# A change to a kernel

A Trainium2 kernel in raw Bass. Each change is traced through the code before it is run; then its result is given, and at the end why.

## The inputs

From the reference program:

~~~python
D_MODEL = 2048
BATCH = 1
SEQ = 256
DEPTH = 1
MIX_WIDTH = D_MODEL
GROUP_WIDTH = MIX_WIDTH // 4
HEAD_DIM = 128
N_HEADS_PER_MIXER = GROUP_WIDTH // HEAD_DIM
CHUNK = 128
SHORT_CONV = 3
CONFORMER_CONV = 31
POOL_WINDOWS = (2, 4, 8, 16)
POOL_GROUP = GROUP_WIDTH // len(POOL_WINDOWS)
D_FF = ((8 * D_MODEL // 3 + 255) // 256) * 256
PLE_DIM = 256
EPS = 1e-6
A_COLS = 2 * GROUP_WIDTH
B_COLS = 3 * GROUP_WIDTH
C_COLS = 2 * GROUP_WIDTH
D_COLS = GROUP_WIDTH
IN_COLS = A_COLS + B_COLS + C_COLS + D_COLS
N_MIXERS = 4
N_SWA = (DEPTH + 3) // N_MIXERS
N_RWKV = (DEPTH + 2) // N_MIXERS
N_MLSTM = (DEPTH + 1) // N_MIXERS
N_FOX = DEPTH // N_MIXERS
SWA_HEAD_DIM = 64
SWA_HEADS = D_MODEL // SWA_HEAD_DIM
SWA_KV_HEADS = SWA_HEADS // 8
SWA_GROUP = SWA_HEADS // SWA_KV_HEADS
SWA_WIDTH = SWA_HEADS * SWA_HEAD_DIM
SWA_KV_WIDTH = SWA_KV_HEADS * SWA_HEAD_DIM
SWA_IN = 2 * SWA_WIDTH + 2 * SWA_KV_WIDTH
SWA_WINDOW = 128
SWA_BLOCK = 128
REL_BUCKETS = 32
RWKV_N_MIX = 6
def setup_inputs(seed=0):
    out = dict(first_inputs(seed))
    for name, value in second_inputs(seed + 1).items():
        if name != "x":
            out[name + "_2"] = value
    return out
def setup_inputs(seed=0):
    import zlib
    import numpy as np
    out = dict(_drawn_inputs(seed))
    spreads = {}
    factors = {'sgu_ln_g': 5.931,
     'sgu_ln_b': 8.0,
     'sgu_b': 4.144,
     'cf_conv_b': 4.358,
     'cf_ln_g': 3.477,
     'cf_ln_b': 8.0,
     'norm_ple_g': 7.846,
     'rel_bias_2': 2.821,
     'swa_norm_2': 4.48,
     'swa_q_gain_2': 8.0,
     'swa_k_gain_2': 8.0,
     'swa_sinks_2': 32.509}
    for name, (base, spread) in spreads.items():
        noise = np.random.default_rng([zlib.crc32(name.encode()), seed]).standard_normal(out[name].shape)
        drawn = base * np.exp(spread * noise) if base else spread * noise
        out[name] = __import__('jax').numpy.asarray(drawn.astype(out[name].dtype))
    for name, factor in factors.items():
        out[name] = (out[name] * factor).astype(out[name].dtype)
    return out
~~~

## The kernel

This version passes the check below. Parts that the changes do not touch are left out, as marked.

~~~python
import numpy as np
from contextlib import ExitStack
import concourse.bass as bass
import concourse.mybir as mybir
F32 = mybir.dt.float32
F32R = mybir.dt.float32r
ALU = mybir.AluOpType
ACT = mybir.ActivationFunctionType
AX = mybir.AxisListType.X
P = 128
D = 2048
S = 256
T = S // P
CW = 512
NG = D // CW
KT = D // P
CK = 2
# ... lines 18 to 22 left out
HD = 64
HG = 8
# ... lines 25 to 34 left out
PAIR_UNIT, DOWN_UNIT = [], []
for _m in range(PAIRS):
    PAIR_UNIT.append(len(UNITS))
    UNITS += [(8, "d" if _m else "a"), (8, "d")]
    if _m in (3, 7, 10):
        DOWN_UNIT.append(len(UNITS))
        UNITS += [(2 * (_m % 4 + 1), "d")] * 4
# ... lines 42 to 44 left out
UNITS += [(8, "a")] * 9
SO_UNIT = len(UNITS)
UNITS += [(8, "d")] * 4
START = [sum(n for n, _ in UNITS[:u]) for u in range(len(UNITS) + 1)]
CHUNKS = START[-1]
PROJ_UNIT, OUT_UNIT = 8, 12
WOVEN = [(0, c) for c in range(6)] + [(1, c) for c in range(6)] + [(0, 6), (0, 7), (1, 6), (1, 7)]
# ... lines 52 to 63 stand in the diff
        m = next((m for m in range(1, PAIRS) if START[PAIR_UNIT[m]] == s), None)
        if m is None:
            order.append(("n", s, s))
            s += 1
            continue
        for p in PLAN:
            if p[0] == "n":
                order.append(("n", s + RAW_PLAN.index(p), None))
            else:
                order.append((p[0], s + RAW_PLAN.index(("g", p[1])), s + RAW_PLAN.index(("u", p[1]))))
# ... lines 74 to 76 left out
OWN = {}
# ... lines 78 to 82 left out
        OWN[_b] = LAST_READ[_b] = _v
    if _kind == "t":
        LAST_READ[_b] = _v
    if _kind == "s":
        LAST_READ[_a] = _v
QUADS = sorted({(_a, _b) for _kind, _a, _b in SPLITS if _kind == "g"})
PAIR_SPLIT = [OWN[START[u]] for u in PAIR_UNIT]
# ... lines 90 to 96 stand in the diff
LAST_CHUNK[DOWN_UNIT[2]] = OWN[START[DOWN_UNIT[2]] + 9] + 1
LAST_CHUNK[PLE_UNIT] = OWN[START[PLE_UNIT] + 13] + 1
LAST_CHUNK[SO_UNIT] = OWN[START[SO_UNIT] + 13] + 1
HALVES = "d" + "fx" + "xx" * 3 + "d" + "dx" + "aa" + "xx" + "dd" + "aa" + "xx"
H_MIX, H_X, H_VEC, H_INIT, H_PZ, H_PO, H_CB, H_CN, H_OA = 0, 1, 9, 10, 12, 14, 16, 18, 20
M_HC, M_SC, M_BG = range(3)
H_SWA = len(HALVES)
# ... lines 104 to 138 left out
def build(nc, x, p, norm_mix_g, w_in, sgu_ln_g, sgu_ln_b, sgu_w, sgu_b, sc_conv_w, cf_conv_w,
# ... lines 140 to 151 left out
    with ExitStack() as ctx:
        def sb(name, shape, dt=F32):
            return ctx.enter_context(nc.sbuf_tensor(name, shape, dt))
        def bank(name):
            return ctx.enter_context(nc.psum_tensor(name, [P, 512], F32))
        def sem(name):
            return ctx.enter_context(nc.semaphore(name))
        w_raw = sb("w_raw", [P, RAW, CK, CW])
        w_hi = sb("w_hi", [P, SPL, CK, CW], F32R)
        w_lo = sb("w_lo", [P, SPL, CK, CW], F32R)
        with ExitStack() as first:
            yh, yl = (first.enter_context(nc.sbuf_tensor(n, [P, KT, S], F32R)) for n in ("yh", "yl"))
        with ExitStack() as second:
            third_bias = second.enter_context(nc.sbuf_tensor("third_bias", [P, D], F32))
            prob = [second.enter_context(nc.sbuf_tensor(f"prob{i}", [P, 1024], F32)) for i in range(2)]
            other_bias = second.enter_context(nc.sbuf_tensor("other_bias", [P, D], F32))
            prob += [second.enter_context(nc.sbuf_tensor(f"prob{i}", [P, 1024], F32)) for i in range(2, 4)]
        oh, ol = sb("oh", [P, KT, S], F32R), sb("ol", [P, KT, S], F32R)
        hh, hl = sb("hh", [P, KT, S], F32R), sb("hl", [P, KT, S], F32R)
# ... lines 171 to 181 stand in the diff
        def feat(i):
            return tile[i][:].rearrange("p (k n) -> p k n", k=4)
        ident = sb("ident", [P, P])
        vec = sb("vec", [P, 114])
        cw = sb("cw", [P, TAPS * 4])
        gfs = sb("gfs", [P, KT])
        gqk = sb("gqk", [P, 1])
        sinks = sb("sinks", [P, 32])
        neg_sinks = sb("neg_sinks", [P, 32])
        rcount = sb("rcount", [P, 4, 16])
        first16 = sb("first16", [P, 4, 16])
        minus_half = sb("minus_half", [P, 16])
        ssq = sb("ssq", [P, 4, T, NG])
        ssq_x1 = sb("ssq_x1", [P, T])
        ms = sb("ms", [P, 12, 16])
        eps_ms = sb("eps_ms", [P, 12, 16])
        rs = sb("rs", [P, 12, 16])
        rr = sb("rr", [P, T])
        st = sb("st", [P, 8, 6])
        mv = sb("mv", [P, 8, 2])
        cst = sb("cst", [P, T, 6])
        cmv = sb("cmv", [P, T, 2])
        smx = sb("smx", [P, 12, 8])
        negm = sb("negm", [P, 12, 8])
        ssink = sb("ssink", [P, 12, 8])
        ssum = sb("ssum", [P, 12, 8])
        rden = sb("rden", [P, 12, 8])
# ... lines 209 to 211 left out
        acc_pair = [ctx.enter_context(nc.psum_tensor(f"acc{i}", [P, T, CW], F32)) for i in range(2)]
        acc = [[acc_pair[i][:, t] for t in range(T)] for i in range(2)]
        tp = [bank(f"tp{i}") for i in range(2)]
        sp = [bank(f"sp{i}") for i in range(2)]
# ... lines 216 to 225 left out
        used = sem("used")
        left = {"a": sem("left_act"), "d": sem("left_dve")}
# ... lines 228 to 275 left out
        y_sums = sem("y_sums")
        y_sums_high = sem("y_sums_high")
        y_sums_low = sem("y_sums_low")
        w_sums = sem("w_sums")
        m1_copied = sem("m1_copied")
        mixed_up = sem("mixed_up")
# ... lines 282 to 284 left out
        def wait_left(eng, u):
            e = UNITS[u][1]
            n = sum(1 for _, o in UNITS[:u + 1] if o == e)
            eng.wait_ge(left[e], n)
        def wait_unit(eng, u):
            eng.wait_ge(used, LAST_CHUNK[u])
        def wait_low(eng, v):
            s = SPLITS[v][1]
            if s in POOL_LOW:
                eng.wait_ge(low_by_pool, POOL_LOW.index(s) + 1)
# ... lines 295 to 336 left out
        def turn_buffers(n):
            if n < T_PLE:
                return tile[2][:], tile[3][:]
            if n < T_K:
                i = 2 * ((n - T_PLE) % 2)
                return tile[2 + i][:], tile[3 + i][:]
            if n == T_K:
                return wide[:, 0, 1024:], wide[:, 0, 1024:]
            i = (n - T_OG) % 2
            return tile[(5, 3)[i]][:], tile[(5, 3)[i]][:]
# ... lines 347 to 360 left out
        block = ctx.enter_context(nc.Block())
        @block.sync
        def _(sp_):
            def load(s, view, k, col):
                if s >= RAW:
                    wait_raw_read(sp_, s - RAW)
                sp_.dma_start(w_raw[:, s % RAW], view[:, bass.ds(k, CK), bass.ds(col, CW)]).then_inc(
# ... lines 368 to 374 left out
            def put(n):
                sp_.wait_ge(blocks_done, n + 1)
                sp_.dma_start(parked[:, :], turn_buffers(n)[0]).then_inc(blocks_out, 16)
# ... lines 378 to 381 left out
            def fetch(n):
                sp_.wait_ge(blocks_out, 16 * (n + 1))
                from_quarters(turn_buffers(n)[1], parked, turned)
# ... lines 385 to 396 left out
            for c in range(8):
                cols = slice(S * c, S * (c + 1))
                sp_.dma_start(resid[:, :, cols], x_v[:, :, cols]).then_inc(x_in[c], 16)
                load(c, win_v, CK * c, CW * IN_ORDER[0])
            for dst, src in small_loads:
                sp_.dma_start(dst, src).then_inc(params_in, 16)
            for u in range(1, 8):
                for c in range(8):
                    load(START[u] + c, win_v, CK * c, CW * IN_ORDER[u])
                    if 8 * u + c in (28, 44, 52):
                        put_mixed((28, 44, 52).index(8 * u + c))
                    if 8 * u + c in (30, 46, 54):
                        fetch_mixed((30, 46, 54).index(8 * u + c))
            for j in range(NG):
                load(START[PROJ_UNIT + j], wpp_v, 0, CW * j)
            for j in range(NG):
                for c in range(8):
                    load(START[OUT_UNIT + j] + c, wout_v, OUT_ROWS[c], CW * j)
                    if j >= 2 and c == 4:
                        move(T_FFN + j - 2)
            def load_pair(m):
# ... lines 418 to 424 stand in the diff
                if n in (4, 12):
                    move(T_FFN + 2 + n // 8)
            for r in range(3):
                for m in range(4 * r, min(4 * r + 4, PAIRS)):
                    if m:
                        load_pair(m)
                for n, (d, c) in enumerate(DOWN if r < 2 else TAIL):
                    load(START[DOWN_UNIT[r]] + n, wd_v, r * KT + CK * c, CW * d)
# ... lines 433 to 436 left out
            for n, (j, c) in enumerate(DOWN):
                load(START[PLE_UNIT] + n, wpg_v, CK * c, CW * j)
# ... lines 439 to 448 left out
            for s in range(BY_ACT[0]):
                v, c = divmod(s, 8)
                load(ATT + s, swi_v, CK * c, CW * SWA_ORDER[v])
# ... lines 452 to 478 left out
            for j in range(NG - 1):
                wait_left(sp_, SO_UNIT + j)
                sp_.dma_start(out_v[:, :, CW * j:CW * (j + 1)], resid[:, :, CW * j:CW * (j + 1)]).then_inc(stored, 16)
            for t in range(T):
                sp_.wait_ge(last_sums, t + 1)
                sp_.dma_start(out_v[:, t, 3 * CW:], resid[:, t, 3 * CW:]).then_inc(stored, 16)
            sp_.wait_ge(stored, 16 * (NG - 1 + T))
        @block.gpsimd
        def _(pool):
# ... lines 488 to 496 left out
            for dst, src in other_loads:
                pool.dma_start(dst, src).then_inc(late_in, 16)
# ... lines 499 to 502 left out
            def rsqrt(k, src, n, scale):
                pool.wait_ge(want, k + 1)
                pool.tensor_scalar(eps_ms[:, k, 0:n], src, scale, EPS, ALU.mult, ALU.add).then_inc(eps_done, 1)
# ... lines 506 to 517 left out
            def load_bias(g):
                src = bass.AP(bias_rows.tensor, g * HG * 3 * P, [[1, P], [3 * P, HG], [1, 2 * P]])
                pool.dma_start(bias_of(g), src).then_inc(bias_tile[g % 3], 16)
            def weights_low(i):
# ... lines 522 to 524 left out
                pool.tensor_tensor(w_lo[:, v % SPL], w_raw[:, s % RAW], w_hi[:, v % SPL].bitcast(F32),
                                   ALU.subtract).then_inc(low_by_pool, 1)
# ... lines 527 to 533 left out
            for g in range(4):
                wait_left(pool, SWA_UNIT + 1 + g)
                pool.tensor_tensor(tile[5][:], tile[1][:], tile[1][:], ALU.mult).then_inc(q_squares, 1)
# ... lines 537 to 548 left out
        def _(act):
            def load(s):
                wait_raw_read(act, s - RAW)
                v, c = divmod(s - ATT, 8)
                col = CW * SWA_ORDER[v]
                act.dma_start(w_raw[:, s % RAW], swi_v[:, CK * c:CK * (c + 1), col:col + CW]).then_inc(raw_in[s % RAW], 16)
            def split(s):
                split_high(OWN[s])
            def split_high(v):
                kind, a, b = SPLITS[v]
                s = b if kind in "ut" else a
                q = QUADS.index((a, b)) if kind != "n" else None
# ... lines 561 to 566 left out
                if v >= SPL:
                    act.wait_ge(used, v - SPL + 1)
                if kind == "u":
                    act.activation(w_hi[:, v % SPL, 1], w_raw[:, s % RAW, 1], ACT.Copy).then_inc(hi_ready, 1)
                else:
                    act.activation(w_hi[:, v % SPL], w_raw[:, s % RAW], ACT.Copy).then_inc(hi_ready, 1)
            def take(u, dst, func, scale):
# ... lines 574 to 577 left out
                last.then_inc(left["a"], 1)
            def high(h, dst, gains=None, halves=2):
                for i in range(halves):
                    wait_half(act, h + i)
                    if gains is None:
                        last = act.activation(dst[:, 2 * i:2 * i + 2], half_tile(h + i), ACT.Copy)
                    else:
                        for k in range(2):
                            last = act.activation(dst[:, 2 * i + k], half_tile(h + i)[:, k], ACT.Copy,
                                                  scale=gains[:, 2 * i + k:2 * i + k + 1])
                    last.then_inc(feat_hi, 1)
            def turned_high(n, dst, gains=None):
# ... lines 590 to 597 stand in the diff
                last.then_inc(turned_hi, 1)
            def ffn_turned_high(j):
                turned_high(T_FFN + j, yh[:, 4 * j:4 * j + 4], vec[:, V_FFN + 4 * j:V_FFN + 4 * j + 4])
            def ple_turned_high(j):
                turned_high(T_PLE + j, yh[:, 4 * j:4 * j + 4], vec[:, V_PLE + 4 * j:V_PLE + 4 * j + 4])
            def swa_turned_high(j):
                turned_high(T_SWA + j, hh[:, 4 * j:4 * j + 4], gfs[:, 4 * j:4 * j + 4])
            def keys():
                act.wait_ge(turned, 64 * (T_K + 1))
                for t in range(T):
                    last = act.activation(quarters(feat(3))[:, :, t], turned_tile(T_K)[:, :, t], ACT.Copy)
                last.then_inc(turned_hi, 1)
            def copy(h, dst, scale=1.0):
                for i in range(2):
                    wait_half(act, h + i)
                    act.activation(dst[:, 512 * i:512 * (i + 1)], tp[(h + i) % 2][:], ACT.Copy,
                                   scale=scale).then_inc(tp_left["a"], 1)
            def copy_mixed(i, dst):
                act.wait_ge(mixed_in, 64 * (i + 1))
                for t in range(T):
                    last = act.activation(quarters(dst)[:, :, t], mixed_tile(i)[:, :, t], ACT.Copy)
                last.then_inc(mix_copied, 1)
            def conv_product(lag):
                n = BY_PRODUCT.index(CONV_CHUNKS[lag])
                if n == 0:
                    act.wait_ge(mix_copied, M_HC + 1)
                if n >= 2:
                    act.wait_ge(conv, 4 * (CONV_CHUNKS.index(BY_PRODUCT[n - 2]) + 1))
                for f in range(4):
                    src, w_, _ = conv_operands(lag, f)
                    last = act.activation(lag_tile[n % 2][:, f, lag:S], src, ACT.Copy, scale=w_)
                last.then_inc(lag_product, 1)
            def square(row, j, junk=6):
                if row or j:
                    act.wait_ge(squares, 8 * row + 2 * j)
                for t in range(T):
                    act.activation(tok(junk)[:, t], resid[:, t, CW * j:CW * (j + 1)], ACT.Square,
# ... lines 635 to 639 left out
            for u in range(8):
                for c in range(8):
                    s = START[u] + c
                    if s == 0:
                        act.wait_ge(raw_in[0], 16)
                        act.activation(w_hi[:, 0, 0], w_raw[:, 0, 0], ACT.Copy).then_inc(w0_half, 1)
                        act.activation(w_hi[:, 0, 1], w_raw[:, 0, 1], ACT.Copy).then_inc(hi_ready, 1)
# ... lines 647 to 655 left out
                    if (u, c) == (1, 5):
                        wait_half(act, H_INIT + 1)
                        act.activation(hh[:, 12:14], half_tile(H_INIT + 1), ACT.Copy).then_inc(feat_hi, 1)
                        act.wait_ge(bias_psum, 1)
                        act.activation(tile[4][0:32, 512:896], sp[0][0:32, 0:384], ACT.Copy).then_inc(bias_sb, 1)
# ... lines 661 to 673 left out
                    if (u, c) == (6, 2):
                        act.wait_ge(gated_conv, 1)
                        act.activation(hh[:, 0:4], feat(5), ACT.Copy).then_inc(mix_hi, 1)
                    if (u, c) == (6, 3):
                        act.wait_ge(mix_blocks, M_SC + 1)
                        take(U_D, tok(3), ACT.Copy, rx)
# ... lines 680 to 691 left out
            take(PROJ_UNIT, wide_v[:, :, 0:CW], ACT.Copy, 1.0)
            for j in range(NG):
                for c in range(8):
                    split(START[OUT_UNIT + j] + c)
                    if j == 0 and c < 3:
                        take(PROJ_UNIT + 1 + c, wide_v[:, :, CW * (c + 1):CW * (c + 2)], ACT.Copy, 1.0)
                    if (j, c) == (0, 1):
                        wait_half_left(act, H_PO + 1)
                        for i in range(2):
                            wait_half(act, H_CN + i)
                            for k in range(2):
                                f = 2 * i + k
                                last = act.activation(feat(6)[:, f], half_tile(H_CN + i)[:, k], ACT.Silu,
# ... lines 705 to 708 left out
                        act.activation(hh[:, 12:16], feat(6), ACT.Copy).then_inc(mix_hi, 1)
                    if (j, c) == (0, 3):
                        high(H_OA, hh[:, 8:12])
                    if j and c == 4:
                        wait_left(act, OUT_UNIT + j - 1)
                        if j == 1:
                            act.wait_ge(mix_ready, 2)
                        square(1, j - 1)
# ... lines 717 to 722 stand in the diff
                    if c == 1:
                        ffn_turned_high(2)
                    if c == 4:
                        wait_left(act, OUT_UNIT + 3)
# ... lines 727 to 736 stand in the diff
            def hidden_high(m):
# ... lines 738 to 745 stand in the diff
                    last = act.activation(tok(0)[:, t], tok(0)[:, t], ACT.Silu, scale=rf[:, t:t + 1])
                last.then_inc(silu_done, 1)
            def pair(m):
                for i in range(len(PLAN)):
                    split_high(PAIR_SPLIT[m] + i)
                    if m % 4 and i == HIGH_AT:
                        hidden_high(m - 1)
                    if i == M1_AT:
                        copy_m1(m)
                    if i == SILU_AT:
# ... lines 756 to 767 left out
            for n in range(len(TAIL)):
# ... lines 769 to 771 left out
                if n in (14, 16, 22):
                    d = (14, 16, 22).index(n)
                    wait_left(act, DOWN_UNIT[2] + d)
                    square(2, d)
                if n in (19, 22):
                    ple_turned_high((19, 22).index(n))
# ... lines 778 to 809 left out
            def keep_output(g, r):
# ... lines 811 to 814 left out
                src = tp[h % 2][:, 0:HD * nh].rearrange("p (q k n) -> p k q n", q=4, n=32)
                act.activation(dst.rearrange("p k (q n) -> p k q n", q=4), src, ACT.Copy).then_inc(tp_left["a"], 1)
            def og_high(g):
                act.wait_ge(og_ready, g + 1)
                q = slice(4 * g, 4 * g + 4)
                act.activation(oh[:, q], out_t[:, q], ACT.Copy).then_inc(turned_hi, 1)
# ... lines 821 to 879 left out
        def _(dve):
# ... lines 881 to 888 left out
            def split_low(v):
# ... lines 890 to 892 left out
                if kind == "u":
                    dve.tensor_tensor(w_lo[:, v % SPL, 1], w_raw[:, s % RAW, 1], w_hi[:, v % SPL, 1].bitcast(F32),
                                      ALU.subtract).then_inc(lo_ready, 1)
                    dve.wait_ge(lo_ready, v + 1)
                    sum_weights(a, b)
                else:
                    dve.tensor_tensor(w_lo[:, v % SPL], w_raw[:, s % RAW], w_hi[:, v % SPL].bitcast(F32),
                                      ALU.subtract).then_inc(lo_ready, 1)
                if v and SPLITS[v - 1][0] == "u":
                    last_sum(*SPLITS[v - 1][1:])
            def sum_weights(a, b):
                q = QUADS.index((a, b))
                g, u = w_raw[:, a % RAW], w_raw[:, b % RAW]
                tops = w_raw[:, a % RAW:a % RAW + 2, 0]
                dve.tensor_tensor(tops, u, tops, ALU.subtract).then_inc(w_sums, 1)
                dve.wait_ge(w_sums, 3 * q + 1)
                dve.tensor_tensor(u[:, 1], u[:, 1], g[:, 0], ALU.subtract).then_inc(w_sums, 1)
            def last_sum(a, b):
                q = QUADS.index((a, b))
                g, u = w_raw[:, a % RAW], w_raw[:, b % RAW]
                dve.wait_ge(w_sums, 3 * q + 2)
                dve.tensor_tensor(g[:, 1], g[:, 1], u[:, 1], ALU.subtract).then_inc(w_sums, 1)
            def low(h, dst, hi, gains=None, halves=2):
                for i in range(halves):
                    if h + i != H_X:
                        dve.wait_ge(feat_hi, hi_count(h + i))
                    if gains is None:
                        last = dve.tensor_tensor(dst[:, 2 * i:2 * i + 2], half_tile(h + i),
                                                 hi[:, 2 * i:2 * i + 2].bitcast(F32), ALU.subtract)
                    else:
                        for k in range(2):
                            f = 2 * i + k
                            last = dve.scalar_tensor_tensor(dst[:, f], half_tile(h + i)[:, k], gains[:, f:f + 1],
# ... lines 926 to 947 stand in the diff
                turned_low(T_FFN + j, yl[:, q], yh[:, q], vec[:, V_FFN + 4 * j:V_FFN + 4 * j + 4])
            def ple_turned_low(j):
                q = slice(4 * j, 4 * j + 4)
                turned_low(T_PLE + j, yl[:, q], yh[:, q], vec[:, V_PLE + 4 * j:V_PLE + 4 * j + 4])
            def swa_turned_low(j):
                q = slice(4 * j, 4 * j + 4)
                turned_low(T_SWA + j, hl[:, q], hh[:, q], gfs[:, q])
            def add_resid(u, j):
                wait_unit(dve, u)
                for t in range(T):
                    cols = resid[:, t, CW * j:CW * (j + 1)]
                    last = dve.tensor_tensor(cols, acc[u % 2][t], cols, ALU.add)
                last.then_inc(left["d"], 1)
            def request(k, count):
                dve.wait_ge(squares, count)
                dve.tensor_reduce(ms[:, k, 0:T], ssq[:, {R_X: 0, R_FFN: 1, R_PLE: 2, R_FIN: 3}[k]], AX,
                                  ALU.add).then_inc(want, 1)
            rx = rs[:, R_X]
            wait_half(dve, H_MIX)
            dve.tensor_copy(vec[:, V_MIX:V_MIX + KT], tp[H_MIX % 2][:, 0:KT]).then_inc(tp_left["d"], 1)
            def turn_mixed(i, src):
                into = mixed[i % 2].rearrange("p (r k t n) -> p k r t n", r=4, k=4, t=T)
                for t in range(T):
                    last = dve.transpose(into[:, :, :, t], src[:, t].rearrange("p (k r n) -> p k r n", k=4, r=4))
                last.then_inc(mix_blocks, 1)
            def conv_steps(lag):
                if CONV_CHUNKS[lag] in BY_PRODUCT:
                    n = BY_PRODUCT.index(CONV_CHUNKS[lag])
                    dve.wait_ge(conv, 4 * lag)
                    dve.wait_ge(lag_product, n + 1)
                    dst = feat(1)[:, :, lag:S]
                    dve.tensor_tensor(dst, dst, lag_tile[n % 2][:, :, lag:S], ALU.add).then_inc(conv, 4)
                    return
                for f in range(4):
                    dst, (src, w_, bias) = feat(1)[:, f, lag:S], conv_operands(lag, f)
                    if lag == 0:
                        dve.tensor_scalar(dst, src, w_, bias, ALU.mult, ALU.add).then_inc(conv, 1)
                    else:
                        dve.wait_ge(conv, 4 * (lag - 1) + f + 1)
                        dve.scalar_tensor_tensor(dst, src, w_, dst, ALU.mult, ALU.add).then_inc(conv, 1)
            for u in range(8):
                for c in range(8):
# ... lines 990 to 992 left out
                    if s == 0:
                        wait_half_left(dve, H_MIX)
                        wait_half(dve, H_X)
                        for k in range(CK):
                            dve.tensor_scalar(yh[:, k], half_tile(H_X)[:, k], x_gain[:, k:k + 1], None,
                                              ALU.mult).then_inc(x0_high, 1)
                        dve.wait_ge(x0_high, CK)
# ... lines 1000 to 1005 left out
                    if (u, c) == (1, 3):
                        wait_half(dve, H_VEC)
                        dve.tensor_copy(vec[:, KT:114], tp[H_VEC % 2][:, KT:114])
                        dve.tensor_copy(cw[:], tp[H_VEC % 2][:, P:P + TAPS * 4]).then_inc(tp_left["d"], 1)
                        wait_half_left(dve, H_VEC)
                        dve.tensor_tensor(gfs[:], vec[:, V_FIN:V_FIN + KT], vec[:, V_SWA:V_SWA + KT],
                                          ALU.mult).then_inc(prod, 1)
# ... lines 1013 to 1017 left out
                    if (u, c) == (1, 4):
                        wait_half(dve, H_INIT)
                        dve.tensor_copy(tile[7][:, 0:512], tp[H_INIT % 2][:]).then_inc(tp_left["d"], 1)
                    if (u, c) == (1, 5):
                        low(H_INIT + 1, hl[:, 12:14], hh[:, 12:14], halves=1)
                    if (u, c) == (2, 3):
# ... lines 1024 to 1028 left out
                        last.then_inc(left["d"], 1)
# ... lines 1030 to 1036 left out
                    if (u, c) == (4, 3):
# ... lines 1038 to 1042 left out
                        last.then_inc(left["d"], 1)
# ... lines 1044 to 1046 left out
                    if (u, c) == (5, 2):
                        dve.wait_ge(mix_copied, M_SC + 1)
                        for lag in range(3):
                            for f in range(4):
                                col = V_SC + 4 * (2 - lag) + f
                                src, dst = feat(4)[:, f, 0:S - lag], feat(5)[:, f, lag:S]
# ... lines 1053 to 1066 left out
                    if (u, c) == (6, 3):
                        dve.wait_ge(mix_hi, 1)
                        dve.tensor_tensor(hl[:, 0:4], feat(5), hh[:, 0:4].bitcast(F32), ALU.subtract).then_inc(mix_ready, 1)
# ... lines 1070 to 1077 left out
                    if (u, c) == (7, 1):
# ... lines 1079 to 1081 left out
                        for f, w in enumerate(WINDOWS):
                            y_ = (a, b)[f % 2][:, f]
# ... lines 1084 to 1122 left out
            for t in range(T):
                dve.tensor_scalar(tok(4)[:, t], tp[(H_CB + t) % 2][:], cmv[:, t, 0:1], rs[:, R_CONF, t:t + 1],
                                  ALU.subtract, ALU.mult).then_inc(tp_left["d"], 1)
            for j in range(NG):
                for c in range(8):
                    split(START[OUT_UNIT + j] + c)
                    if (j, c) == (0, 0):
                        wait_left(dve, U_U)
                        dve.wait_ge(sgu_sum, 1)
                        for t in range(T):
                            for h in range(4):
                                cols = slice(P * h, P * (h + 1))
                                last = dve.scalar_tensor_tensor(tok(5)[:, t, cols], sp[t][:, cols],
                                                                vec[:, V_SB + h:V_SB + h + 1], tok(3)[:, t, cols],
                                                                ALU.add, ALU.mult)
                        last.then_inc(oa_ready, 1)
                    if (j, c) == (0, 2):
                        dve.wait_ge(mix_hi, 2)
                        dve.tensor_tensor(hl[:, 12:16], feat(6), hh[:, 12:16].bitcast(F32), ALU.subtract).then_inc(mix_ready, 1)
# ... lines 1142 to 1145 left out
                    if j and c == 4:
                        wait_left(dve, OUT_UNIT + j - 1)
                        turn(T_FFN + j - 1, resid[:, :, CW * (j - 1):CW * j])
# ... lines 1149 to 1151 left out
            def hidden_of_first():
                wait_left(dve, FFN_UNIT)
                wait_unit(dve, FFN_UNIT + 1)
                for t in range(T):
                    last = dve.scalar_tensor_tensor(tok(1)[:, t], acc[(FFN_UNIT + 1) % 2][t], rf[:, t:t + 1],
                                                    tok(0)[:, t], ALU.mult, ALU.mult)
                last.then_inc(left["d"], 1)
            def hidden(m):
                if m == 0:
                    hidden_of_first()
# ... lines 1162 to 1168 stand in the diff
                    last = dve.scalar_tensor_tensor(up[:, t], up[:, t], rf[:, t:t + 1], tok(0)[:, t], ALU.mult, ALU.mult)
                last.then_inc(up_sum, 1)
            def turn_hidden(m):
                if m:
                    dve.wait_ge(up_sum, m)
                else:
                    wait_left(dve, FFN_UNIT + 1)
                turn(T_HID + m, tok(1))
            def hidden_low(m):
# ... lines 1178 to 1212 stand in the diff
                    if c == 1:
                        ffn_turned_low(2)
                    if c == 3:
                        add_resid(OUT_UNIT + 3, 3)
                    if c == 4:
                        wait_left(dve, OUT_UNIT + 3)
                        turn(T_FFN + 3, resid[:, :, 3 * CW:])
                    if c == 5:
                        request(R_FFN, 16)
                    if c == 9:
# ... lines 1223 to 1232 stand in the diff
                    split_low(PAIR_SPLIT[m] + i)
                    if m % 4 and i == HIDDEN_AT:
                        hidden(m - 1)
                    if m % 4 == 0 and i == HIDDEN_AT:
# ... lines 1237 to 1248 stand in the diff
                    if m:
                        pair(m)
                for n in range(len(DOWN)):
                    split(START[DOWN_UNIT[r]] + n)
                    if n == 3:
                        hidden(4 * r + 3)
                    if n == 4:
                        turn_hidden(4 * r + 3)
                    if n == 9:
                        hidden_low(4 * r + 3)
                    if n in (17, 19, 27):
                        d = (17, 19, 27).index(n)
# ... lines 1261 to 1263 left out
            for n in range(len(TAIL)):
# ... lines 1265 to 1269 left out
                if n == 9:
                    hidden_low(PAIRS - 1)
                if n in (13, 15, 21):
                    d = (13, 15, 21).index(n)
                    add_resid(DOWN_UNIT[2] + d, d)
                if n in (14, 16, 22):
                    d = (14, 16, 22).index(n)
                    wait_left(dve, DOWN_UNIT[2] + d)
                    turn(T_PLE + d, resid[:, :, CW * d:CW * (d + 1)])
                if n in (19, 22):
                    ple_turned_low((19, 22).index(n))
            def add_gated(j):
                wait_left(dve, PLE_UNIT + j)
                step(dve.tensor_tensor(tok(0), tok(0), wide[:, :, CW * j:CW * (j + 1)], ALU.mult))
                cols = resid[:, :, CW * j:CW * (j + 1)]
                dve.tensor_tensor(cols, cols, tok(0), ALU.add).then_inc(x1_ready, 1)
# ... lines 1286 to 1305 left out
            def query_stats(g):
                dve.wait_ge(q_squares, g + 1)
                dve.tensor_reduce(ms[:, R_Q + g, :], tile[5][:].rearrange("p (h n) -> p h n", n=HD), AX,
                                  ALU.add).then_inc(want, 1)
# ... lines 1310 to 1316 left out
            def softmax_max(g, r):
# ... lines 1318 to 1328 left out
                for i in range(nh):
                    src = sp[i % 2][:, w * (i // 2):w * (i // 2) + w]
# ... lines 1331 to 1339 left out
                dve.tensor_tensor(ssink[:, n, 0:nh], sinks[:, of_group], negm[:, n, 0:nh], ALU.add).then_inc(smax, 1)
# ... lines 1341 to 1347 left out
            def scale_gate(g):
# ... lines 1349 to 1351 left out
                dve.tensor_tensor(gate_, gate_, by, ALU.mult).then_inc(gate_scaled, 1)
# ... lines 1353 to 1363 left out
            def og_low(g):
                dve.wait_ge(turned_hi, T_OG + g + 1)
                q = slice(4 * g, 4 * g + 4)
                dve.tensor_tensor(ol[:, q], out_t[:, q], oh[:, q].bitcast(F32), ALU.subtract).then_inc(turned_lo, 1)
            for v in range(9):
                for c in range(8):
# ... lines 1370 to 1387 left out
                    if (v, c) == (1, 2):
                        dve.wait_ge(got, R_SWA + 1)
                        dve.tensor_tensor(rr[:], rs[:, R_FIN, 0:T], rs[:, R_SWA, 0:T], ALU.mult).then_inc(prod, 1)
# ... lines 1391 to 1449 left out
            for t in range(T):
                dve.wait_ge(last_bank, t + 1)
                cols = resid[:, t, 3 * CW:]
                dve.tensor_tensor(cols, acc[(SO_UNIT + 3) % 2][t], cols, ALU.add).then_inc(last_sums, 1)
        @block.tensor
        def _(pe):
            def chunk(s, u, c, xh, xl, by_bank=None):
# ... lines 1457 to 1471 left out
                if by_bank is None:
                    last.then_inc(used, 1)
# ... lines 1474 to 1499 left out
            pe.transpose(tp[H_MIX % 2][:, 0:KT], tile[0][0:KT, 0:P], ident[0:KT, 0:KT]).then_inc(tp_ready, 1)
# ... lines 1501 to 1509 left out
            def first_chunk(c):
# ... lines 1511 to 1534 left out
                products(yl, w_hi, False, True).then_inc(used, 1)
# ... lines 1536 to 1609 left out
            def pair(m):
                gate_, up = acc[PAIR_UNIT[m] % 2], acc[(PAIR_UNIT[m] + 1) % 2]
                m1, m5, m6, m7 = tp[0][:], tp[1][:], sp[0][:], sp[1][:]
                products = {"n0": [gate_[0], gate_[1]] * CK, "n1": [up[0], up[1]] * CK,
                            "g": [m1, gate_[0]], "u": [up[0]], "t": [m7, m6], "s": [m5, gate_[1]]}
                left_over = {}
                for p in PLAN:
# ... lines 1617 to 1619 left out
                def product(bank_, xh, xl, v, k):
                    left_over[id(bank_)] -= 1
                    pe.matmul(bank_, xh, w_lo[:, v % SPL, k], start=id(bank_) not in begun, stop=False)
                    begun.add(id(bank_))
                    pe.matmul(bank_, xh, w_hi[:, v % SPL, k], start=False, stop=False)
                    return pe.matmul(bank_, xl, w_hi[:, v % SPL, k], start=False, stop=left_over[id(bank_)] == 0)
                def tokens(q, k, t):
                    f, tk = CK * q + k, slice(P * t, P * (t + 1))
                    return yh[:, f, tk], yl[:, f, tk]
                def sums(q, f):
                    return y_sums_hi[:, q, f], y_sums_lo[:, q, f]
                waited = set()
                def first_of(unit):
                    if unit not in waited:
                        waited.add(unit)
                        wait_left(pe, unit - 2)
                for i, p in enumerate(PLAN):
                    v = PAIR_SPLIT[m] + i
                    kind, q = p[0], p[-1]
                    if kind == "n":
                        first_of(PAIR_UNIT[m] + p[1])
                    if kind == "g":
                        first_of(PAIR_UNIT[m])
                        if q == 0 and m > 1:
                            pe.wait_ge(mixed_up, 3 * (m - 1))
                        if q == 0 and m == 1:
                            pe.wait_ge(y_sums_low, 1)
                    if kind == "u":
                        first_of(PAIR_UNIT[m] + 1)
                    wait_low(pe, v)
                    if kind == "n":
                        for t in range(T):
                            for k in range(CK):
                                last = product((gate_, up)[p[1]][t], *tokens(q, k, t), v, k)
                    if kind == "g":
# ... lines 1655 to 1666 stand in the diff
            for r in range(3):
                for m in range(4 * r, min(4 * r + 4, PAIRS)):
                    if m:
                        pair(m)
                for n, (d, c) in enumerate(DOWN if r < 2 else TAIL):
                    if n == 0:
                        pe.wait_ge(turned_lo, T_HID + min(4 * r + 3, PAIRS - 1))
# ... lines 1674 to 1676 left out
            for n, (j, c) in enumerate(DOWN):
                if j == 0 and c in (0, 2, 4, 6):
                    pe.wait_ge(turned_lo, T_PLE + c // 2 + 1)
                chunk(START[PLE_UNIT] + n, PLE_UNIT + j, c, yh, yl)
            def score(g, r):
# ... lines 1682 to 1690 left out
                for i in range(nh):
                    h = h0 + i
                    rows_ = slice(HD * (h % 2), HD * (h % 2) + HD)
                    last = pe.matmul(sp[i % 2][:, w * (i // 2):w * (i // 2) + w],
                                     feat(4)[rows_, h // 2, P * t:P * (t + 1)], feat(3)[rows_, g, 0:w],
# ... lines 1696 to 1744 left out
def kernel(**inputs):
# ... lines 1746 to 1759 left out
    bias_rows = nc.dram_tensor("bias_rows", (32, 3 * P), _mybir.dt.float32, kind="Internal").ap()
# ... lines 1761 to 1763 left out
~~~

## The check

Each version is built for the chip and then run in the instruction-level simulator with its race detector on. The run must end, and the outputs must be finite and agree with the reference within bounds. A version can fail by a data race, a semaphore race, a deadlock, NaN or inf, wrong values, a read of memory that it has not written, or a refusal by the build. The simulator fills memory that was never written with NaN and refuses most reads of bytes that still belong to an earlier tile.

## Change 1, to the kernel above

~~~diff
--- before.py
+++ after.py
@@ -52,12 +52,13 @@
 DOWN = WOVEN + [(d, c) for d in (2, 3) for c in range(8)]
 TAIL = [(0, c) for c in range(4)] + [(1, c) for c in range(4)] + [(0, 4), (0, 5), (1, 4), (1, 5)]
 TAIL += [(d, c) for d in (2, 3) for c in range(6)]
-PLAN = [("n", 0, 2), ("n", 0, 3), ("n", 0, 4), ("g", 0), ("u", 0), ("n", 0, 5), ("t", 0), ("n", 0, 6), ("s", 0),
-        ("n", 0, 7), ("g", 1), ("u", 1), ("n", 1, 2), ("t", 1), ("s", 1)]
-PLAN += [("n", 1, c) for c in range(3, 8)]
-RAW_PLAN = [("n", 0, 2), ("n", 0, 3), ("g", 0), ("u", 0), ("n", 0, 4), ("n", 0, 5), ("n", 0, 6), ("n", 0, 7),
-            ("g", 1), ("u", 1)] + [("n", 1, c) for c in range(2, 8)]
-HIDDEN_AT, TURN_AT, HIGH_AT, M1_AT, MIX_AT, GATE_AT, SILU_AT = 2, 4, 9, 16, 16, 17, 18
+PLAN = [("n", 0, 3), ("g", 0), ("n", 0, 4), ("u", 0), ("n", 0, 5), ("t", 0), ("s", 0), ("n", 1, 3), ("g", 1), ("u", 1),
+        ("n", 0, 6), ("n", 0, 7), ("g", 2), ("u", 2), ("t", 1), ("s", 1), ("t", 2), ("s", 2)]
+PLAN += [("n", 1, c) for c in range(4, 8)]
+RAW_PLAN = [("n", 0, 3), ("g", 0), ("u", 0), ("n", 0, 4), ("n", 0, 5), ("n", 1, 3), ("g", 1), ("u", 1), ("n", 0, 6),
+            ("n", 0, 7), ("g", 2), ("u", 2)] + [("n", 1, c) for c in range(4, 8)]
+HIDDEN_AT, TURN_AT, HIGH_AT, M1_AT, MIX_AT, GATE_AT, SILU_AT = 2, 5, 20, 16, 20, 20, 21
+TRIPLES = 3
 def split_order():
     order, s = [], 0
     while s < CHUNKS:
@@ -90,7 +91,7 @@
 LAST_CHUNK = {u: OWN[START[u + 1] - 1] + 1 for u in range(len(UNITS))}
 LAST_CHUNK[FFN_UNIT] = OWN[START[FFN_UNIT] + 13] + 1
 for _m in range(1, PAIRS):
-    LAST_CHUNK[PAIR_UNIT[_m]] = PAIR_SPLIT[_m] + PLAN.index(("s", 1)) + 1
+    LAST_CHUNK[PAIR_UNIT[_m]] = PAIR_SPLIT[_m] + PLAN.index(("s", TRIPLES - 1)) + 1
     LAST_CHUNK[PAIR_UNIT[_m] + 1] = PAIR_SPLIT[_m] + len(PLAN)
 LAST_CHUNK[DOWN_UNIT[0]] = OWN[START[DOWN_UNIT[0]] + 13] + 1
 LAST_CHUNK[DOWN_UNIT[1]] = OWN[START[DOWN_UNIT[1]] + 13] + 1
@@ -171,11 +172,12 @@
         resid = sb("resid", [P, T, D])
         wide = sb("wide", [P, T, D])
         big = sb("big", [P, D])
-        tile = [sb(f"tile{i}", [P, 1024]) for i in range(4)]
+        gates = sb("gates", [P, 4, CW])
+        tile = [gates[:].rearrange("p i n -> p (i n)")[:, 1024 * i:1024 * (i + 1)] for i in range(2)]
+        tile += [sb(f"tile{i}", [P, 1024]) for i in range(2, 4)]
         with ExitStack() as first:
-            y_sums_hi, y_sums_lo = (first.enter_context(nc.sbuf_tensor(n, [P, 2, 4, P], F32R))
+            y_sums_hi, y_sums_lo = (first.enter_context(nc.sbuf_tensor(n, [P, TRIPLES, 4, P], F32R))
                                     for n in ("y_sums_hi", "y_sums_lo"))
-            mixes = first.enter_context(nc.sbuf_tensor("mixes", [P, 4, CW], F32))
         tile += [sb(f"tile{i}", [P, 1024]) for i in range(4, 8)]
         def tok(i):
             return tile[i][:].rearrange("p (t n) -> p t n", t=T)
@@ -418,7 +420,7 @@
                 for i, p in enumerate(RAW_PLAN):
                     view = wu_v if p[0] == "u" or p[:2] == ("n", 1) else wg_v
                     load(START[PAIR_UNIT[m]] + i, view, CK * p[-1], CW * m)
-                    if m % 4 and i == 9:
+                    if m % 4 and i == 8:
                         move(T_HID + m - 1)
             for n, (i, c) in enumerate(WOVEN):
                 load(START[FFN_UNIT] + n, (wg_v, wu_v)[i], CK * c, 0)
@@ -590,8 +592,7 @@
                 act.wait_ge(turned, 64 * (n + 1))
                 src, dst = turned_tile(n), quarters(dst)
                 if gains is None:
-                    for t in range(T):
-                        last = act.activation(dst[:, :, t], src[:, :, t], ACT.Copy)
+                    last = act.activation(dst, src, ACT.Copy)
                 else:
                     for k in range(4):
                         last = act.activation(dst[:, k], src[:, k], ACT.Copy, scale=gains[:, k:k + 1])
@@ -717,6 +718,7 @@
                     if j >= 2 and c == 1:
                         ffn_turned_high(j - 2)
             rf = rs[:, R_FFN]
+            y_wide = gates[:, 0:TRIPLES].rearrange("p q (f n) -> p q f n", f=4)
             def first_pair():
                 for c in range(16):
                     split(START[FFN_UNIT] + c)
@@ -727,10 +729,9 @@
                         square(1, 3)
                     if c == 9:
                         ffn_turned_high(3)
-                    if c == 13:
+                    if c == 12:
                         act.wait_ge(y_sums, 5)
-                        act.activation(y_sums_hi[:].rearrange("p q f n -> p (q f n)"), tile[1][:],
-                                       ACT.Copy).then_inc(y_sums_high, 1)
+                        act.activation(y_sums_hi[:], y_wide, ACT.Copy).then_inc(y_sums_high, 1)
                     if c == 15:
                         act.wait_ge(got, R_FFN + 1)
                         take(FFN_UNIT, tok(0), ACT.Silu, rf)
@@ -738,8 +739,8 @@
                 q = 4 * (m % 4)
                 turned_high(T_HID + m, hh[:, q:q + 4])
             def copy_m1(m):
-                act.wait_ge(used, PAIR_SPLIT[m] + PLAN.index(("g", 1)) + 1)
-                act.activation(mixes[:, 0], tp[0][:], ACT.Copy).then_inc(m1_copied, 1)
+                act.wait_ge(used, PAIR_SPLIT[m] + PLAN.index(("g", TRIPLES - 1)) + 1)
+                act.activation(gates[:, 0], tp[0][:], ACT.Copy).then_inc(m1_copied, 1)
             def gate(m):
                 act.wait_ge(gate_sum, m)
                 for t in range(T):
@@ -926,22 +927,18 @@
                                                             hi[:, f].bitcast(F32), ALU.mult, ALU.subtract)
                     last.then_inc(tp_left["d"], 1)
             def turn(n, src):
-                into = turn_buffers(n)[0].rearrange("p (r k t n) -> p k r t n", r=4, k=4, t=T)
-                for t in range(T):
-                    block = src[:, t].rearrange("p (k r n) -> p k r n", k=4, r=4)
-                    last = dve.transpose(into[:, :, :, t], block)
+                into = turn_buffers(n)[0].rearrange("p (r k t n) -> p k t r n", r=4, k=4, t=T)
+                last = dve.transpose(into, src.rearrange("p t (k r n) -> p k t r n", k=4, r=4))
                 last.then_inc(blocks_done, 1)
             def turned_low(n, dst, hi, gains=None):
                 dve.wait_ge(turned_hi, n + 1)
                 src, dst, hi = turned_tile(n), quarters(dst), quarters(hi.bitcast(F32))
                 if gains is None:
-                    for t in range(T):
-                        last = dve.tensor_tensor(dst[:, :, t], src[:, :, t], hi[:, :, t], ALU.subtract)
+                    last = dve.tensor_tensor(dst, src, hi, ALU.subtract)
                 else:
                     for k in range(4):
-                        for t in range(T):
-                            last = dve.scalar_tensor_tensor(dst[:, k, t], src[:, k, t], gains[:, k:k + 1], hi[:, k, t],
-                                                            ALU.mult, ALU.subtract)
+                        last = dve.scalar_tensor_tensor(dst[:, k], src[:, k], gains[:, k:k + 1], hi[:, k],
+                                                        ALU.mult, ALU.subtract)
                 last.then_inc(turned_lo, 1)
             def ffn_turned_low(j):
                 q = slice(4 * j, 4 * j + 4)
@@ -1162,7 +1159,8 @@
                     return
                 up = tok(1)
                 wait_unit(dve, PAIR_UNIT[m] + 1)
-                dve.tensor_tensor(up, acc_pair[(PAIR_UNIT[m] + 1) % 2][:], mixes[:, 1::2], ALU.add).then_inc(left["d"], 1)
+                dve.wait_ge(mixed_up, 3 * m)
+                dve.tensor_tensor(gates[:, 2:4], acc_pair[(PAIR_UNIT[m] + 1) % 2][:], gates[:, 2:4], ALU.add).then_inc(left["d"], 1)
                 wait_left(dve, PAIR_UNIT[m] + 1)
                 dve.wait_ge(silu_done, m)
                 for t in range(T):
@@ -1178,35 +1176,36 @@
                 q = slice(4 * (m % 4), 4 * (m % 4) + 4)
                 turned_low(T_HID + m, hl[:, q], hh[:, q])
             def mix(m):
-                m1, m5, m6, m7 = mixes[:, 0], tp[1][:], sp[0][:], sp[1][:]
+                m5, m6, m7 = tp[1][:], sp[0][:], sp[1][:]
                 wait_unit(dve, PAIR_UNIT[m])
                 dve.wait_ge(m1_copied, m)
-                dve.tensor_tensor(mixes[:, 1], m6, m1, ALU.add).then_inc(mixed_up, 1)
+                dve.tensor_tensor(gates[:, 2], m6, gates[:, 0], ALU.add).then_inc(mixed_up, 1)
                 dve.wait_ge(mixed_up, 3 * m - 2)
-                dve.tensor_tensor(mixes[:, 2], m7, mixes[:, 1], ALU.add).then_inc(mixed_up, 1)
+                dve.tensor_tensor(gates[:, 1], m7, gates[:, 2], ALU.add).then_inc(mixed_up, 1)
                 dve.wait_ge(mixed_up, 3 * m - 1)
-                dve.tensor_tensor(mixes[:, 1::2], m5.unsqueeze(1).to_broadcast([P, 2, CW]), mixes[:, 1:3],
+                dve.tensor_tensor(gates[:, 2:4], m5.unsqueeze(1).to_broadcast([P, 2, CW]), gates[:, 1:3][:, ::-1],
                                   ALU.add).then_inc(mixed_up, 1)
             def sum_gate(m):
-                dve.tensor_tensor(tok(0), acc_pair[PAIR_UNIT[m] % 2][:], mixes[:, 0::2], ALU.add).then_inc(left["d"], 1)
+                dve.tensor_tensor(gates[:, 0:2], acc_pair[PAIR_UNIT[m] % 2][:], gates[:, 0:2], ALU.add).then_inc(left["d"], 1)
                 wait_left(dve, PAIR_UNIT[m])
                 dve.engine_nop().then_inc(gate_sum, 1)
             def sum_y(i):
-                y_ = tile[0][:].rearrange("p (q k t n) -> p q k t n", q=2, k=2, t=T)
+                y_ = gates[:, 0:TRIPLES].rearrange("p q (k t n) -> p q k t n", k=2, t=T)
                 a11, a12, a21, a22 = y_[:, :, 0, 0], y_[:, :, 1, 0], y_[:, :, 0, 1], y_[:, :, 1, 1]
-                s1, s2, s3, s4 = (tile[1][:].rearrange("p (q f n) -> p q f n", q=2, f=4)[:, :, f] for f in range(4))
-                dve.wait_ge(y_sums, i) if i else None
+                if i:
+                    dve.wait_ge(y_sums, i)
                 if i == 0:
-                    q = slice(0, 4)
-                    dve.tensor_tensor(feat(0), yh[:, q].bitcast(F32), yl[:, q].bitcast(F32), ALU.add).then_inc(y_sums, 1)
+                    k = slice(0, CK * TRIPLES)
+                    dve.tensor_tensor(gates[:, 0:TRIPLES].rearrange("p q (k n) -> p (q k) n", k=2), yh[:, k].bitcast(F32),
+                                      yl[:, k].bitcast(F32), ALU.add).then_inc(y_sums, 1)
                 if i == 1:
-                    dve.tensor_tensor(s1, a21, a22, ALU.add).then_inc(y_sums, 1)
+                    dve.tensor_tensor(a22, a21, a22, ALU.add).then_inc(y_sums, 1)
                 if i == 2:
-                    dve.tensor_tensor(s2, s1, a11, ALU.subtract).then_inc(y_sums, 1)
+                    dve.tensor_tensor(a21, a11, a21, ALU.subtract).then_inc(y_sums, 1)
                 if i == 3:
-                    dve.tensor_tensor(s3, a11, a21, ALU.subtract).then_inc(y_sums, 1)
+                    dve.tensor_tensor(a11, a22, a11, ALU.subtract).then_inc(y_sums, 1)
                 if i == 4:
-                    dve.tensor_tensor(s4, a12, s2, ALU.subtract).then_inc(y_sums, 1)
+                    dve.tensor_tensor(a12, a12, a11, ALU.subtract).then_inc(y_sums, 1)
             def first_pair():
                 for c in range(16):
                     split(START[FFN_UNIT] + c)
@@ -1223,10 +1222,10 @@
                         ffn_turned_low(3)
                     if c in (6, 7, 8, 10, 11):
                         sum_y((6, 7, 8, 10, 11).index(c))
-                    if c == 14:
+                    if c == 13:
                         dve.wait_ge(y_sums_high, 1)
-                        dve.tensor_tensor(y_sums_lo[:].rearrange("p q f n -> p (q f n)"), tile[1][:],
-                                          y_sums_hi[:].rearrange("p q f n -> p (q f n)").bitcast(F32),
+                        y_wide = gates[:, 0:TRIPLES].rearrange("p q (f n) -> p q f n", f=4)
+                        dve.tensor_tensor(y_sums_lo[:], y_wide, y_sums_hi[:].bitcast(F32),
                                           ALU.subtract).then_inc(y_sums_low, 1)
             def pair(m):
                 for i in range(len(PLAN)):
@@ -1237,12 +1236,12 @@
                         add_resid(DOWN_UNIT[m // 4 - 1] + 3, 3)
                     if m % 4 and i == TURN_AT:
                         turn_hidden(m - 1)
-                    if m % 4 and i == HIGH_AT:
-                        hidden_low(m - 1)
                     if i == MIX_AT:
                         mix(m)
                     if i == GATE_AT:
                         sum_gate(m)
+                    if m % 4 and i == HIGH_AT:
+                        hidden_low(m - 1)
             first_pair()
             for r in range(2):
                 for m in range(4 * r, 4 * r + 4):
@@ -1655,12 +1654,12 @@
                         product(m1, *tokens(q, 0, 0), v, 0)
                         last = product(gate_[0], *tokens(q, 1, 0), v, 1)
                     if kind == "u":
-                        last = product(up[0], *sums(q, 3), v, 1)
+                        last = product(up[0], *sums(q, 2), v, 1)
                     if kind == "t":
-                        product(m7, *sums(q, 2), v, 0)
-                        last = product(m6, *sums(q, 1), v, 1)
+                        product(m7, *sums(q, 1), v, 0)
+                        last = product(m6, *sums(q, 0), v, 1)
                     if kind == "s":
-                        product(m5, *sums(q, 0), v, 0)
+                        product(m5, *sums(q, 3), v, 0)
                         last = product(gate_[1], *tokens(q, 1, 1), v, 1)
                     last.then_inc(used, 1)
             first_pair()
~~~

### Trace

1. The diff, in order.
- `PLAN`, `RAW_PLAN`: three triples (q = 0, 1, 2); PLAN has 22 entries, RAW_PLAN 16. The `_AT` positions move.
- `LAST_CHUNK[PAIR_UNIT]` ends at `("s", 2)`.
- SBUF: `gates` [P,4,512] holds tiles 0 and 1; `y_sums_*` grow to three; `mixes` goes.
- `move` trigger 9 to 8.
- `turned_high`, `turn`, `turned_low`: per-t loops merged.
- ACT `first_pair`: y high part at c 12, from `gates[:, 0:3]`.
- `copy_m1`, `hidden`, `mix`, `sum_gate`: `gates` replaces `mixes`.
- `sum_y`: in place in `gates`.
- DVE `first_pair`: low part at c 13; `pair` order.
- PE: new indices into `sums`.

2. Algebra of `sum_y`. With `(k t n)`, f = 2k + t: a11 = f0, a21 = f1, a12 = f2, a22 = f3. Step 1: f3 = a21 + a22 (old s1). Step 2: f1 = a11 - a21 (old s3). Step 3: f0 = f3 - a11 (old s2). Step 4: f2 = a12 - f0 (old s4). Each step waits `y_sums >= i`. PE takes `sums(q, 3)` for m5, 1 for m7, 0 for m6 and 2 for up, each the old s1, s3, s2, s4. Values agree.

3. Source rows for q = 2 are yh/yl 4 and 5, the yl rows filled by `ffn_turned_low(1)`. At c 3 DVE issues `add_resid`, and at c 4 waits on that op's `left`. That op is later on the in-order DVE queue than the yl write, so yl is complete by c 6.

4. Indices of the pair. PLAN: g at 1, 8, 12; u at 3, 9, 13; t at 5, 14, 16; s at 6, 15, 17. `copy_m1` waits for used of index 12, the last m1 product, from ACT position 16: reachable. `mix` at 20 waits for index 17: m5, m6 and m7 are finished (t 2 at 16, s 2 at 17). All n0 entries end by 11, the last g is at 12 and the last s at 17, so gate banks are finished too. ACT at 20 runs `hidden_high(m-1)`, whose turn DVE issued at 5; DVE's `hidden_low` follows `sum_gate`; ACT's gate at 21 waits `gate_sum`. No cycle shows.

5. Does `mix` alias wrongly? gates2 = m6 + m1; gates1 = m7 + gates2; then out rows 2, 3 = m5 + (gates2, gates1). Row 2 is replaced at its own position, row 3 is no input. Then `sum_gate` adds rows 0, 1: m1 and m7+m6+m1, as the old `0::2`. `hidden` adds rows 2, 3, the old `1::2`, after `mixed_up >= 3m`. `sum_gate` overwrites row 1 just after DVE's third op reads it; the Trainium skill's VectorE page says a next op starts only when the pipe has emptied, which covers a write after a read, unlike a read after a write.

6. Does `copy_m1(m)` write gates row 0 while `hidden(m-1)` still reads `tok(0)`? For m % 4 nonzero, hidden is at DVE index 2, and ACT waits for used of index 12, which needs low halves that DVE issues after index 2. Otherwise hidden ran in the DOWN stretch, earlier still. Ordered, assuming at least one low of indices 3 to 12 stays on DVE; the `u` kinds use DVE for `sum_weights`.

7. SBUF overlay. `y_sums_*` now take 12 KiB under tiles 4 to 6, against 16 KiB with `mixes`. `square(1, 3)` writes tile 6 on ACT before the high part, and DVE's low write waits `y_sums_high`, so it is ordered. Tile 4 and 6 uses in TAIL follow all pairs. Space does not grow.

8. Weight slots: `tops = w_raw[:, a % RAW:a % RAW + 2, 0]` needs a % RAW below RAW - 1. Starts of g are s+1, s+6, s+10; RAW is left out. With RAW 8 and s = 116 the slots are 5, 2, 6, all legal. The value itself is unseen, so nothing is concluded.

9. Merged operands. `turn`: destination strides k 64, t 32 merge to eight steps of 32, then r 256, n 1; the source merges r and n into 128. Three free dims each. The `[:, k]` form of `scalar_tensor_tensor` has three. Legal in shape.

10. Now the y sums against the first gate. Formerly DVE's low part read tile 1; ACT's `take(FFN_UNIT, tok(0), ACT.Silu, rf)` wrote tile 0. Now DVE at c 13 reads `gates[:, 0:TRIPLES]`, rows 0 to 2, and `tok(0)` is rows 0 and 1. Does anything make ACT's take at c 15 wait for that read?
- `y_sums_low` is incremented by that read. The printed wait is PE's, `if q == 0 and m == 1: pe.wait_ge(y_sums_low, 1)`, in pair 1. ACT shows none.
- ACT at c 15 waits `got >= R_FFN + 1`, which descends from DVE's request at c 5, before the read.
- The take needs its unit complete: `LAST_CHUNK[FFN_UNIT] = OWN[START[FFN_UNIT] + 13] + 1`, used through chunk 13. Chunk 13 needs the low split issued by `split(START[FFN_UNIT] + 13)`. DVE's loop issues `split` first, and only then reaches `if c == 13`, waits `y_sums_high`, and subtracts. So chunk 13 can be used by PE with the subtraction not yet started.

11. Other edges to test. ACT's split of chunk 15 waits `used >= v - SPL + 1`, i.e. chunk 15 - SPL. Only SPL = 1 would reach chunk 14, whose low follows the subtraction on DVE; with two or more slots it reaches chunk 13 at most. SPL is left out, though a rotating `v % SPL` buffer suggests several slots. The raw load of chunk 15 waits on a read RAW chunks back. ACT's own high copy precedes DVE's read, the wrong direction. The body of `take` is left out; formerly it needed no such wait since tile 0's last y reader was covered by `y_sums >= 5`. No printed line closes it.

12. The effect: ACT writes `gates[:, 0:2]` with SiLU while DVE may read the same bytes for `y_sums_lo`. In practice PE's chunk 13 products take time, so values may come out right, but the order rests on timing only. A race detector that looks for ordering should report it before any output comparison.

13. Weighing: the algebra, counters, overlay and pair order hold. The one unclosed access is DVE's read of rows 0 and 1 at c 13 against ACT's write at c 15, an unordered read and write in SBUF on every trip through `first_pair`. The forecast is a data race, with the unseen `take` lines, SPL and RAW as the remaining doubt.

Verdict before the run: it fails with a data race (chance of passing: 27 in 100).

### Result

The version was refused by the build.

~~~text
AssertionError: scalar_tensor_tensor: in0 lowers to [[1024, 128], [32, 2], [256, 4], [1, 32]], which has 3 free dimensions of more than one element; the compiler back end takes at most two besides the partition dimension (contiguous dimensions merge: slice or rearrange the operand so that they do, or issue one scalar_tensor_tensor per outer index) (the compiler back end: "ScalarTensorTensor instruction requires 2D or 3D inputs")
  line 880, in build: @block.vector
  line 1147, in _: ffn_turned_low(j - 2)
  line 945, in ffn_turned_low: turned_low(T_FFN + j, yl[:, q], yh[:, q], vec[:, V_FFN + 4 * j:V_FFN + 4 * j + 4])
  line 940, in turned_low: last = dve.scalar_tensor_tensor(dst[:, k], src[:, k], gains[:, k:k + 1], hi[:, k],
~~~

## Trying a fix

The message refuses `in0` of `scalar_tensor_tensor`, which is `src[:, k]` in `turned_low`. Its free dimensions are t (step 32, count 2), r (step 256, count 4) and n (step 1, count 32). Neither t with r nor r with n merges, so three remain where two are allowed. Step 9 counted the same three and called them legal. Merging the t loop set it off. A repair must issue one such operation per k and t, leaving r and n. The gainless `tensor_tensor` differs: k and t merge into eight steps of 32, giving three, as many as each old per-t source had. Step 10's open edge is mended as well: ACT's `take(FFN_UNIT, ...)` writes gates rows 0 and 1 without waiting for DVE's `y_sums_low` read; ACT is the place, since its write must follow.

~~~diff
--- before.py
+++ after.py
@@ -735,4 +735,5 @@
                     if c == 15:
                         act.wait_ge(got, R_FFN + 1)
+                        act.wait_ge(y_sums_low, 1)
                         take(FFN_UNIT, tok(0), ACT.Silu, rf)
             def hidden_high(m):
@@ -938,6 +939,7 @@
                 else:
                     for k in range(4):
-                        last = dve.scalar_tensor_tensor(dst[:, k], src[:, k], gains[:, k:k + 1], hi[:, k],
-                                                        ALU.mult, ALU.subtract)
+                        for t in range(T):
+                            last = dve.scalar_tensor_tensor(dst[:, k, t], src[:, k, t], gains[:, k:k + 1], hi[:, k, t],
+                                                            ALU.mult, ALU.subtract)
                 last.then_inc(turned_lo, 1)
             def ffn_turned_low(j):
~~~

Each scaled low part again has only r and n as free dimensions, and the last operation still carries the single increment, so counts stay. The new ACT wait needs DVE's work at c 13, which needs only ACT's copies up to c 13, so no cycle arises. Remaining risks are later DVE operands, chiefly the reversed slice in `mix` and the merged gainless `tensor_tensor`, and overlays or slots resting on lines left out. A pass is more likely than not. Chance of passing: 77 in 100.

The patched version failed with a data race.

~~~text
RaceCondition: Single-core race (core 0)
WRITE(gates) without proper synchronization with prior op READ(gates) which is DVE instruction #401, but this WRITE is only synchronized with DVE instructions through #400.
Prior Instruction I-4462 : DVE TensorTensor wait:S[mixed_up]>=2 out=[dt.float32@gates_set+1024:[[2048, 128], [1, 1024]]] in=[dt.float32@tp1_set:[[512, 128], [0, 2], [1, 512]], dt.float32@gates_set+1024:[[2048, 128], [-512, 2], [1, 512]]] op=AluOpType.add  update:S[mixed_up]++1
Current Instruction I-4463 : DVE TensorTensor out=[dt.float32@gates_set:[[2048, 128], [1, 1024]]] in=[dt.float32@acc0_set:[[1024, 128], [1, 1024]], dt.float32@gates_set:[[2048, 128], [1, 1024]]] op=AluOpType.add  update:S[left_dve]++1
~~~

### A second try, on top of the first

The first fault is gone: the build went through, and a race that it hid now shows. I-4462 is the third operation of `mix(1)`, reading two rows from offset 1024 with step -512, that is gates rows 2 and 1. I-4463 is `sum_gate(1)`, writing 1024 elements from offset 0, rows 0 and 1. Row 1 is shared, and DVE's last wait, `mixed_up` at 2, covers only #400, the second operation. Step 5 trusted DVE's order for this pair, which the check does not accept. The change set it off by moving the rows of `mix` from mixes into gates, where `sum_gate` writes. A repair can wait for the third operation's increment, count 3m, before that write. `sum_gate` is the place, because the increment already exists; `hidden` already carries this wait and the steps of `sum_y` wait one by one.

~~~diff
--- before.py
+++ after.py
@@ -1189,4 +1189,5 @@
                                   ALU.add).then_inc(mixed_up, 1)
             def sum_gate(m):
+                dve.wait_ge(mixed_up, 3 * m)
                 dve.tensor_tensor(gates[:, 0:2], acc_pair[PAIR_UNIT[m] % 2][:], gates[:, 0:2], ALU.add).then_inc(left["d"], 1)
                 wait_left(dve, PAIR_UNIT[m])
~~~

Each `mix(m)` adds three to `mixed_up` directly before `sum_gate(m)`, so count 3m is reached by work already issued on DVE and no deadlock can follow. The write to row 1 then comes after its last read. The build is complete and `mix(1)` ran clean, so the remaining risk lies in later pairs, the down units and left-out lines that use the tiles over `y_sums_hi` and `y_sums_lo`. A pass is likely. Chance of passing: 85 in 100.

The patched version passed the check.

The build accepted the `turned_low` loop, and the second run shows that the added wait in `sum_gate` cures the race for the check. Nothing ran on a chip. The merged `scalar_tensor_tensor` is given up. The wait before `take` guesses at left-out lines and no run tested it alone. "A repair must issue one such operation per k and t" is too strong: with r fixed, at most two free dimensions remain too.

## Why change 1 failed

The deciding rule comes from the build's message: the compiler back end takes at most two free dimensions for `scalar_tensor_tensor`. The removed loop over t had kept every operand within it.

The race of the first patched run rests on a second rule of the check: on DVE a write needs a wait or an explicit drain that covers the earlier read of those bytes. Before the change `sum_gate` wrote tile 0 while `mix` read `mixes`, so no bytes were shared.

On a chip. The build refuses this version, so no program exists and nothing reaches a chip.

The trace in hindsight. Step 9 went wrong. It counted correctly that "The `[:, k]` form of `scalar_tensor_tensor` has three", then added "Legal in shape". It assumed one limit of free dimensions for every vector instruction. The removed lines, which looped over `t` for exactly this operand, were the sign that three was new for it.

Step 13 therefore ranked the race first, although a build refusal comes before any run. The unordered access of step 10 was not run in the refused version, and the first patch already put a wait before the `take`, so no run shows that race or rules it out.

Step 5 used the VectorE page's pipe flush as an order for the overwrite in `sum_gate`. The Trainium skill's same page says that a next op which is not held starts earlier, so that closure was too strong, and the first patched run reported exactly this pair. Step 13's "The one unclosed access" is therefore false: the patched version passed once `dve.wait_ge(mixed_up, 3 * m)` stood at the head of `sum_gate`.

To carry over. When a change folds a loop into one `scalar_tensor_tensor`, write each operand's strides after merging and count the free dimensions against the limit of two for that instruction. A `tensor_tensor` or transpose that accepts three does not show that it will. When it also puts separate buffers into one, look for a wait between each last read and the next write of the same bytes, even on one engine.
